# A change to a kernel

A Trainium2 kernel in Tile for eight cores. Each change is traced through the code before it is run; then its result is given, and at the end why.

## The inputs

From the reference program:

~~~python
D_MODEL = 1024
BATCH = 1
SEQ = 512
DEPTH = 2
LRU_WIDTH = D_MODEL
LRU_BLOCKS = 8
LRU_BLOCK = LRU_WIDTH // LRU_BLOCKS
CONV_WIDTH = 4
LRU_C = 8.0
FOX_HEADS = 16
FOX_HEAD_DIM = D_MODEL // FOX_HEADS
FOX_WIDTH = FOX_HEADS * FOX_HEAD_DIM
FOX_BLOCK = 128
MLSTM_HEADS = 8
MLSTM_HEAD_DIM = D_MODEL // MLSTM_HEADS
MLSTM_WIDTH = MLSTM_HEADS * MLSTM_HEAD_DIM
MLSTM_CHUNK = 64
N_BRANCHES = 3
PEER_HEADS = 8
PEER_TOPK = 16
N_KEYS = 128
N_EXPERTS = N_KEYS * N_KEYS
PEER_QDIM = 256
PEER_HALF = PEER_QDIM // 2
PEER_BLOCK = 64
NORM_EPS = 1e-6
IN_SIZES = (LRU_WIDTH, 3 * FOX_WIDTH, FOX_HEADS, 3 * MLSTM_WIDTH, 2 * MLSTM_HEADS, MLSTM_WIDTH, N_BRANCHES * D_MODEL)
IN_COLS = LRU_WIDTH + 3 * FOX_WIDTH + FOX_HEADS + 3 * MLSTM_WIDTH + 2 * MLSTM_HEADS + MLSTM_WIDTH + N_BRANCHES * D_MODEL
kernel_name = 'hybrid_rglru_fox_mlstm_peer'
~~~

The reference program's inputs, by name, type and shape, before any split over the cores:

~~~text
x: bfloat16 [1, 512, 1024]
norm1_w: bfloat16 [2, 1024]
w_in: bfloat16 [2, 1024, 11296]
lru_conv_w: bfloat16 [2, 4, 1024]
lru_conv_b: bfloat16 [2, 1024]
lru_wa: bfloat16 [2, 8, 128, 128]
lru_ba: bfloat16 [2, 1024]
lru_wx: bfloat16 [2, 8, 128, 128]
lru_bx: bfloat16 [2, 1024]
lru_lambda: bfloat16 [2, 1024]
fox_fgate_b: bfloat16 [2, 16]
mlstm_igate_b: bfloat16 [2, 8]
mlstm_fgate_b: bfloat16 [2, 8]
mlstm_norm_w: bfloat16 [2, 1024]
merge_gate_b: bfloat16 [2, 3072]
w_br_lru: bfloat16 [2, 1024, 1024]
w_br_fox: bfloat16 [2, 1024, 1024]
w_br_mlstm: bfloat16 [2, 1024, 1024]
w_out: bfloat16 [2, 1024, 1024]
norm2_w: bfloat16 [2, 1024]
peer_wq: bfloat16 [2, 1024, 2048]
peer_subkeys1: bfloat16 [2, 128, 128]
peer_subkeys2: bfloat16 [2, 128, 128]
peer_u: bfloat16 [2, 16384, 1024]
peer_v: bfloat16 [2, 16384, 1024]
final_norm_w: bfloat16 [1024]
~~~

## The kernel

This version passes the check below. Parts that the changes do not touch are left out, as marked.

~~~python
from contextlib import ExitStack
import concourse.bass as bass
from concourse import mybir
from concourse.kernels.custom_comms.mesh import tile_mesh_allgather_device, tile_mesh_alltoall_device
BF = mybir.dt.bfloat16
F16 = mybir.dt.float16
F32 = mybir.dt.float32
U32 = mybir.dt.uint32
ALU = mybir.AluOpType
AF = mybir.ActivationFunctionType
AX = mybir.AxisListType
G8 = [list(range(8))]
EPS = 1e-6
NEG = -3.0e38
C3 = ("core_a", "core_b", "hbm")
def input_shard_spec():
    return {
        "lru_conv_w": (None, None, C3),
        "lru_conv_b": (None, C3),
        "lru_wa": (None, C3, None, None),
        "lru_ba": (None, C3),
        "lru_wx": (None, C3, None, None),
# ... lines 23 to 31 left out
def kernel(tc, ins, outs):
    nc = tc.nc
    V, A, PE, GP, SP = nc.vector, nc.scalar, nc.tensor, nc.gpsimd, nc.sync
    pid = SP.partition_id()
    pidv = V.partition_id()
    NLE, EXPT, GELU = "natural_log_exp_and_others", "exp_and_others", "gelu_apprx_tanh_and_others"
    HF = [slice(0, 32), slice(32, 64)]
    with (
        tc.sbuf_pool(name="const", bufs=1) as cp,
        tc.sbuf_pool(name="wts", bufs=1) as wp,
        tc.sbuf_pool(name="act", bufs=1) as ap_,
        tc.psum_pool(name="ps", bufs=4) as pp,
        tc.manual_schedule(engines={mybir.EngineType.PE, mybir.EngineType.Activation}),
    ):
        def mm_ps(name, dt=F32):
            return pp.tile([128, 512 if dt == F32 else 1024], dt, name=name, tag="mm")
        def sm_ps(name, dt=F32):
            return pp.tile([128, 512 if dt == F32 else 1024], dt, name=name, tag="sm")
        TWO = ("E1", "P", "PT")
        def tl(name, shape, dt, tag):
            return ap_.tile(list(shape), dt, name=name, tag=tag, bufs=2 if tag in TWO else 1)
        def big(name, shape=(128, 8, 1024), dt=BF):
            return wp.tile(list(shape), dt, name=name, tag="big", bufs=5)
        def after(dma, inst):
            tc.add_manual_dep(dma.ins, inst.ins.name,
                              mybir.DependencyInfo(mybir.DependencyClass.Sync, mybir.DependencyReason.SCHED_ONLY),
                              reason="order")
        def preload(s):
            A.preload_act_table_set(s)
        preload(NLE)
        xin = big("xin", (128, 2, 4, 1024), BF)
        x_sb = xin[:, 0]
        xs = xin[:, 1].bitcast(F16)
        for i in range(4):
            SP.dma_start(out=x_sb[:, i, :], in_=ins["x"][0, i * 128:(i + 1) * 128, :])
        xo = tl("xo", [64, 1024], BF, "Et")
        for h in range(2):
            SP.dma_start(out=xo[HF[h], :], in_=ins["x"][0, bass.ds(256 * h + pid * 32, 32), :])
        rows = cp.tile([128, 128], BF, name="rows")
        V.memset(rows[:], 0.0)
# ... lines 72 to 74 left out
        SEG = dict(lru=0, fq=1024, fk=2048, fv=3072, mq=4112, mk=5136, mv=6160, mo=7200,
                   g0=8224, g1=9248, g2=10272)
        WO = {s: i * 128 for i, s in enumerate(("lru", "fq", "fk", "mq", "mk", "mo", "g0", "g1", "g2", "fv", "mv", "g"))}
        def load_win(l):
            wt = wp.tile([128, 8 * 1568], BF, name=f"win{l}", tag="win")
# ... lines 80 to 85 left out
            wgl = cp.tile([128, 8, 32], BF, name=f"wgl{l}", tag="wgl")
            def ld(s):
                SP.dma_start(out=v[s], in_=wl[:, :, bass.ds(SEG[s] + pid * 128, 128)])
# ... lines 89 to 110 left out
        gbb = cp.tile([128, 2], BF, name="gbb")
# ... lines 112 to 118 left out
        identh = cp.tile([128, 128], F16, name="identh")
        identb = cp.tile([128, 128], BF, name="identb")
        identf = cp.tile([128, 128], F32, name="identf")
# ... lines 122 to 125 left out
        onesb = cp.tile([128, 128], BF, name="onesb")
        V.memset(onesb[:], 1.0)
        maskb = cp.tile([128, 128], F16, name="maskb")
# ... lines 129 to 131 left out
        mask01 = cp.tile([128, 128], F16, name="mask01")
# ... lines 133 to 135 left out
        iota = cp.tile([128, 128], F16, name="iota")
        GP.iota(iota[:], pattern=[[1, 128]], base=0, channel_multiplier=0,
                allow_small_or_imprecise_dtypes=True)
        sel = cp.tile([128, 16, 8, 16], F16, name="sel")
# ... lines 140 to 142 left out
        self_ = cp.tile([128, 3, 128], F32, name="selrows")
# ... lines 144 to 148 left out
        selcol = cp.tile([128, 2], F32, name="selcol")
# ... lines 150 to 153 left out
        one11 = cp.tile([128, 1], F32, name="one11")
        V.memset(one11[:], 1.0)
        epsc = cp.tile([128, 1], F32, name="epsc")
        V.memset(epsc[:], EPS)
        tiny = cp.tile([128, 1], F32, name="tiny")
        V.memset(tiny[:], 1e-37)
        ones256 = onesb[:, 0:1].broadcast_to([128, 256])
        PTV = (0, 2, 3)
        def bass_pair(t, base):
            return [t[:, base:base + 128], t[:, base + 256:base + 384]]
        ssq = cp.tile([128, 12], F32, name="ssq")
# ... lines 165 to 175 left out
        cols = cp.tile([128, 128], F32, name="cols")
# ... lines 177 to 196 left out
        gb = cp.tile([128, 2], F32, name="gb")
        V.tensor_copy(gb[:], gbb[:])
        half = cp.tile([128, 16], F32, name="half")
# ... lines 200 to 206 left out
        lamt = cp.tile([128, 12], F32, name="lamt")
# ... lines 208 to 213 left out
        kk = cp.tile([128, 4], F32, name="kk")
        V.tensor_scalar(kk[:, 0:2], lamt[:, 8:10], 4.0, None, ALU.mult)
        V.tensor_scalar(kk[:, 2:4], lamt[:, 8:10], -4.0, None, ALU.mult)
        tsel = cp.tile([128, 16], F32, name="tsel")
        V.tensor_reduce(tsel[:], sel[:, :, :, 0], axis=AX.X, op=ALU.add)
        tselh = cp.tile([128, 16], F16, name="tselh")
        V.tensor_copy(tselh[:], tsel[:])
        hmask = cp.tile([128, 8], F32, name="hmask")
        V.tensor_reduce(hmask[:], sel[:, :, :, 0].rearrange("p t h -> p h t"), axis=AX.X, op=ALU.add)
        xT = cp.tile([128, 8, 64], F32, name="xT")
        def own_x():
            xop = sm_ps("xop", BF)
            for k in range(8):
                PE.transpose(xop[:, k * 64:(k + 1) * 64], xo[:, k * 128:(k + 1) * 128], identb[0:64, 0:64])
            V.tensor_copy(xT[:].rearrange("p k t -> p (k t)"), xop[:, 0:512])
        class Rms:
            def __init__(self, wcol, out, sl=slice(0, 64)):
                self.wcol, self.out, self.sl, self.n = wcol, out, sl, sl.stop - sl.start
            def pre(self):
                n, sl = self.n, self.sl
                self.sq = tl("sq", [128, 8, 64], BF, "mhh")
                A.activation(self.sq[:, :, 0:n], xT[:, :, sl], AF.Square)
                self.xw = tl("xw", [128, 8, 64], F32, "mh")
                V.tensor_tensor(self.xw[:, :, 0:n], xT[:, :, sl], self.wcol.unsqueeze(2).broadcast_to([128, 8, n]),
                                ALU.mult)
            def mm(self):
                n = self.n
                ps = sm_ps("rms")
                for k in range(8):
                    PE.matmul(ps[:, 0:n], lhsT=onesb[:], rhs=self.sq[:, k, 0:n], start=(k == 0), stop=(k == 7))
                rs = tl("rs", [128, 2, 64], F32, "rs")
                A.activation(rs[:, 0, 0:n], ps[:, 0:n], AF.Ln, bias=epsc[:], scale=1.0 / 1024)
                A.activation(rs[:, 1, 0:n], rs[:, 0, 0:n], AF.Exp, scale=-0.5)
                V.tensor_tensor(self.out, self.xw[:, :, 0:n], rs[:, 1:2, 0:n].broadcast_to([128, 8, n]), ALU.mult)
        UT = wp.tile([128, 16, 8, 128], BF, name="UT")
        def load_u(l, i):
            return SP.dma_start(out=UT[:, i].rearrange("p k e -> p (k e)"),
                                in_=ins["peer_u"][l][i * 128:(i + 1) * 128, :])
        class Ustream:
            def __init__(self):
                self.i = 0
            def go(self, n):
                for _ in range(n):
                    i = self.i
                    if i >= 16:
                        return
                    utp = mm_ps("utp", BF)
                    for k in range(8):
                        PE.transpose(utp[:, k * 128:(k + 1) * 128], UT[:, i, k, :], identb[:])
                    (V.tensor_copy if i % 2 == 0 else A.copy)(UT[:, i].rearrange("p k e -> p (k e)"), utp[:])
                    self.i += 1
        class Mixer:
            def __init__(self, l, w, xnT):
                self.l, self.w, self.xnT = l, w, xnT
                self.first = None
                self.scr = big(f"scr{l}", (128, 4096), F32)
                self.grow = self.scr[:, 0:2048].rearrange("p (j t) -> p j t", j=4)
                self.gz = self.grow[:, 1, :]
                self.lr = self.grow
                self.negc = self.scr[:, 2048:3072].rearrange("p (j t) -> p j t", j=2)
                self.Mb = self.scr[:, 3072:3584]
                self.og = self.scr[:, 3584:4096]
                self.zp = tl("zp", [128, 515], F32, "zp")
                V.memset(self.zp[:, 0:3], 0.0)
                self.lrx = tl("lrx", [128, 512], F32, "lrx")
                self.fqT = tl("fqT", [128, 512], F16, "fqT")
                self.fkT = tl("fkT", [128, 512], F16, "fkT")
                self.mqT = tl("mqT", [128, 512], F16, "mqT")
                self.mkT = tl("mkT", [128, 512], F16, "mkT")
                self.vx = tl("vx", [128, 4, 257], F16, "vx")
                V.memset(self.vx[:, :, 256:257], 1.0)
                self.xc = tl("xc", [128, 512], F32, "xc")
                self.xch = tl("xch", [128, 512], F16, "E1")
                self.yb = tl("yb", [128, 4, 128], F16, "E1")
                self.snd = tl("snd", [128, 8, 6, 64], F16, "A8")
                self.fst = tl("fst", [128, 4, 3, 2], F32, "fst")
                self.ss = tl("ss", [128, 2, 512], F32, "D4")
                self.col = tl("col", [128, 4, 5], F32, "col")
                self.Em = tl("Em", [128, 1280], F16, "C4")
                self.mst = tl("mst", [128, 4, 12], F32, "mst")
                self.mh = None
                self.mr = tl("mr", [128, 8], F32, "mr")
                self.mhh = None
                self.P, self.PT, self.sp, self.op = {}, {}, {}, {}
            def proj(self, seg, h):
                ps = mm_ps("proj")
                for k in range(8):
                    m = PE.matmul(ps[:, 0:256], lhsT=self.w[seg][:, k, :], rhs=self.xnT[:, k, 256 * h:256 * h + 256],
                                  start=(k == 0), stop=(k == 7))
                    if h == 1 and self.first is None:
                        self.first = m
                return ps[:, 0:256]
            def hs(self, h):
                return slice(256 * h, 256 * h + 256)
            def p_lru(self, h):
                A.copy(self.zp[:, 3 + 256 * h:259 + 256 * h], self.proj("lru", h))
            def p_g(self, h):
                A.activation(self.gz[:, self.hs(h)], self.proj("g", h), AF.Identity, bias=gb[:, self.l:self.l + 1])
            def p_fq(self, h):
                A.activation(self.fqT[:, self.hs(h)], self.proj("fq", h), AF.Copy, scale=0.125)
            def p_fk(self, h):
                V.tensor_copy(self.fkT[:, self.hs(h)], self.proj("fk", h))
            def p_mq(self, h):
                A.activation(self.mqT[:, self.hs(h)], self.proj("mq", h), AF.Copy, scale=128.0 ** -0.5)
            def p_mk(self, h):
                V.tensor_copy(self.mkT[:, self.hs(h)], self.proj("mk", h))
            def p_v(self, i):
                vps = mm_ps("vps")
                for k in range(8):
                    PE.matmul(vps[:, 0:256], lhsT=self.xnT[:, k, i * 128:(i + 1) * 128], rhs=self.w["v"][:, k, :],
                              start=(k == 0), stop=(k == 7))
                V.tensor_copy(self.vx[:, i, 0:256], vps[:, 0:256])
            def slot(self, s, h):
                return self.snd[:, :, s, HF[h]]
            def tok(self, apx):
                return apx.rearrange("p (r j) -> p r j", r=8)
            def p_gate(self, b, h):
                A.activation(self.slot(3 + b, h), self.tok(self.proj(f"g{b}", h)), AF.Tanh, bias=hgb(self.l, b), scale=0.5)
            def p_og(self, h):
                og = self.og[:, self.hs(h)]
                A.activation(og, self.proj("mo", h), AF.Tanh, scale=0.5)
                V.tensor_scalar(og, og, 1.0, hnw(self.l), ALU.add, ALU.mult)
            def g_chain(self, h):
                g, hs = self.grow, self.hs(h)
                gz = self.gz[:, hs]
                t = self.og[:, hs]
                A.activation(t, gz, AF.Abs)
                A.activation(t, t, AF.Exp, scale=-1.0)
                A.activation(t, t, AF.Ln, bias=one11[:])
                V.scalar_tensor_tensor(t, gz, 0.0, t, ALU.min, ALU.subtract)
                V.tensor_tensor_scan(g[:, 3, hs], ones256, t, 0.0 if h == 0 else g[:, 3, 255:256], ALU.mult, ALU.add)
            def g_fix(self, h):
                hs = self.hs(h)
                V.tensor_copy(self.grow[96:97, 3, hs], self.gz[96:97, hs])
            def conv(self, h):
                l, zp, hs = self.l, self.zp, self.hs(h)
                xc = self.xc[:, hs]
                o = 256 * h
                V.tensor_scalar(xc, zp[:, 3 + o:259 + o], cw(l, 3), cvec(0, l), ALU.mult, ALU.add)
                for k in range(3):
                    V.scalar_tensor_tensor(xc, zp[:, k + o:k + o + 256], cw(l, k), xc, ALU.mult, ALU.add)
            def lru_gates(self, h):
                hs = self.hs(h)
                A.copy(self.xch[:, hs], self.xc[:, hs])
                rp = self.rp = mm_ps("rp")
                PE.matmul(rp[:, 0:256], lhsT=self.w["wa"], rhs=self.xch[:, hs], start=True, stop=True)
                PE.matmul(rp[:, 256:512], lhsT=self.w["wx"], rhs=self.xch[:, hs], start=True, stop=True)
            def lru_act(self, h):
                l, hs, lr, rp = self.l, self.hs(h), self.lr, self.rp
                t3, l0, l1, l2 = self.lrx[:, hs], lr[:, 0, hs], lr[:, 1, hs], lr[:, 2, hs]
                A.activation(l0, rp[:, 0:256], AF.Tanh, bias=hba(l), scale=0.5)
                A.activation(l1, rp[:, 256:512], AF.Tanh, bias=hbx(l), scale=0.5)
                A.activation(l2, l0, AF.Exp, bias=kk[:, 2 + l:3 + l], scale=kk[:, 2 + l:3 + l])
                A.activation(l0, l0, AF.Tanh, bias=kk[:, l:l + 1], scale=kk[:, l:l + 1])
                V.tensor_tensor(t3, l2, l2, ALU.mult)
                V.scalar_tensor_tensor(t3, t3, 1.0, l0, ALU.add, ALU.mult)
                V.scalar_tensor_tensor(l1, l1, 1.0, self.xc[:, hs], ALU.add, ALU.mult)
            def lru_end(self, h):
                hs, lr, t3 = self.hs(h), self.lr, self.lrx[:, self.hs(h)]
                A.activation(t3, t3, AF.Ln, bias=tiny[:])
                A.activation(t3, t3, AF.Exp, scale=0.5)
                V.scalar_tensor_tensor(lr[:, 1, hs], lr[:, 1, hs], 0.5, t3, ALU.mult, ALU.mult)
                V.tensor_tensor_scan(lr[:, 0, hs], lr[:, 2, hs], lr[:, 1, hs], 0.0 if h == 0 else lr[:, 0, 255:256],
                                     ALU.mult, ALU.add)
            def lru_out(self, h):
                A.copy(self.slot(0, h), self.tok(self.lr[:, 0, self.hs(h)]))
            def m_eps(self, h):
                hs = self.hs(h)
                eps_ = sm_ps("eps_")
                PE.matmul(eps_[:, 0:256], lhsT=self_[:, 2, :], rhs=self.grow[:, 3, hs], start=True, stop=True)
                V.tensor_tensor_scan(self.Mb[:, hs], ones256, eps_[:, 0:256], 0.0 if h == 0 else self.Mb[:, 255:256],
                                     ALU.mult, ALU.max)
            def m_col(self, h):
                colp = sm_ps("colp")
                for jj in range(2):
                    j = 2 * h + jj
                    PE.matmul(colp[:, 4 * jj:4 * jj + 2], lhsT=self.grow[:, 3, j * 128:(j + 1) * 128], rhs=selcol[:],
                              start=True, stop=True)
                    PE.matmul(colp[:, 4 * jj + 2:4 * jj + 3], lhsT=self.Mb[0:1, j * 128:(j + 1) * 128], rhs=one11[0:1, :],
                              start=True, stop=True)
                c = self.col[:, 2 * h:2 * h + 2, :]
                V.tensor_copy(c[:, :, 0:3], colp[:, 0:8].rearrange("p (j x) -> p j x", j=2)[:, :, 0:3])
                V.tensor_tensor(c[:, :, 3], c[:, :, 1], c[:, :, 2], ALU.add)
                A.activation(c[:, :, 4], c[:, :, 3], AF.Exp, scale=-1.0)
            EB = {0: [(0, [(0, 0, 0), (1, 1, 256)], 384)],
                  1: [(384, [(0, 2, 0), (1, 2, 256)], 512), (896, [(2, 2, 0), (3, 3, 256)], 384)]}
            def epos(self, j, i):
                for base, blks, _ in self.EB[i // 2]:
                    for jj, q0, o in blks:
                        if jj == j:
                            return base + o + (i - q0) * 128
            def m_sp(self, h):
                for gi, (base, blks, n) in enumerate(self.EB[h]):
                    sp = self.sp[gi] = sm_ps("sp")
                    for j, q0, o in blks:
                        w = (2 * h + 2 - q0) * 128
                        PE.matmul(sp[:, o:o + w], lhsT=self.mkT[:, j * 128:(j + 1) * 128],
                                  rhs=self.mqT[:, q0 * 128:q0 * 128 + w], start=True, stop=True)
            def m_E(self, h):
                for gi, (base, blks, n) in enumerate(self.EB[h]):
                    Et = tl("Et", [128, 512], F32, "Et")
                    for j, q0, o in blks:
                        w = (2 * h + 2 - q0) * 128
                        A.activation(Et[:, o:o + w], self.Mb[:, q0 * 128:q0 * 128 + w], AF.Exp,
                                     bias=self.col[:, j, 0:1], scale=-1.0)
                    E = self.Em[:, base:base + n]
                    V.scalar_tensor_tensor(E, Et[:, 0:n], 1.0, self.sp[gi][:, 0:n], ALU.min, ALU.mult)
                    if h == 0 or gi == 1:
                        d = bass_pair(self.Em, base)
                        for x in d:
                            V.tensor_tensor(x, x, mask01[:], ALU.mult)
            def m_nps(self, h):
                if self.mh is None:
                    self.mh = tl("mh", [128, 4, 128], F32, "mh")
                mst, mh = self.mst, self.mh
                nps = sm_ps("nps")
                for ii in range(2):
                    i = 2 * h + ii
                    for j in range(i + 1):
                        e = self.epos(j, i)
                        PE.matmul(nps[:, 129 * ii:129 * ii + 129], lhsT=self.Em[:, e:e + 128], rhs=self.vx[:, j, 128:257],
                                  start=(j == 0), stop=(j == i))
                n3 = nps[:, 0:258].rearrange("p (i c) -> p i c", i=2)
                m2 = mst[:, 2 * h:2 * h + 2, :]
                V.scalar_tensor_tensor(m2[:, :, 1], n3[:, :, 128], -1.0, self.col[:, 2 * h:2 * h + 2, 4], ALU.mult, ALU.max)
                V.tensor_tensor(m2[:, :, 0], n3[:, :, 128], m2[:, :, 1], ALU.max)
                V.reciprocal(m2[:, :, 1], m2[:, :, 0])
                V.tensor_tensor(mh[:, 2 * h:2 * h + 2, :], n3[:, :, 0:128], m2[:, :, 1:2].broadcast_to([128, 2, 128]), ALU.mult)
                for i in (2 * h, 2 * h + 1):
                    V.bn_stats(mst[:, i, 2:8], mh[:, i, :])
                    V.bn_aggr(mst[:, i, 8:10], mst[:, i, 2:8])
            def m_ln(self, h):
                mst, mh, mr = self.mst, self.mh, self.mr
                A.activation(mr[:, 2 * h:2 * h + 2], mst[:, 2 * h:2 * h + 2, 9], AF.Ln, bias=epsc[:])
                A.activation(mr[:, 4 + 2 * h:6 + 2 * h], mr[:, 2 * h:2 * h + 2], AF.Exp, scale=-0.5)
                if self.mhh is None:
                    self.mhh = tl("mhh", [128, 4, 128], F16, "mhh")
                for i in (2 * h, 2 * h + 1):
                    V.tensor_scalar(self.mhh[:, i, :], mh[:, i, :], mst[:, i, 8:9], mr[:, 4 + i:5 + i],
                                    ALU.subtract, ALU.mult)
            def m_out(self, h):
                mtp = sm_ps("mtp", F16)
                for i in range(2):
                    PE.transpose(mtp[:, i * 128:(i + 1) * 128], self.mhh[:, 2 * h + i, :], identh[:])
                V.tensor_tensor(self.slot(2, h), self.tok(mtp[:, 0:256]), self.tok(self.og[:, self.hs(h)]), ALU.mult)
            def f_negc(self, h):
                hs = self.hs(h)
                ncp = sm_ps("ncp")
                for x in range(2):
                    PE.matmul(ncp[:, 256 * x:256 * x + 256], lhsT=self_[:, x, :], rhs=self.grow[:, 3, hs], start=True, stop=True)
                A.copy(self.negc[:, :, hs], ncp[:].rearrange("p (x t) -> p x t", x=2))
            def f_S(self, qt):
                n = (qt + 1) * 128
                fst = self.fst[:, qt]
                for x in range(2):
                    S = mm_ps("S")
                    hp = slice(64 * x, 64 * x + 64)
                    PE.matmul(S[:, 0:n], lhsT=self.fqT[hp, qt * 128:n], rhs=self.fkT[hp, 0:n], start=True, stop=False)
                    PE.matmul(S[:, n - 128:n], lhsT=identh[:], rhs=maskb[:], start=False, stop=True)
                    V.tensor_tensor_reduce(self.ss[:, x, 0:n], S[:, 0:n], self.negc[:, x, 0:n], 1.0, NEG, ALU.add, ALU.max,
                                           fst[:, 0, x:x + 1])
                V.tensor_scalar(fst[:, 1, :], fst[:, 0, :], -1.0, None, ALU.mult)
            def f_E(self, qt):
                n = (qt + 1) * 128
                fst = self.fst[:, qt]
                P = self.P[qt] = tl("P", [128, 2, 512], F16, "P")
                for x in range(2):
                    A.activation(P[:, x, 0:n], self.ss[:, x, 0:n], AF.Exp, bias=fst[:, 1, x:x + 1],
                                 accum_out=fst[:, 2, x:x + 1])
                V.reciprocal(fst[:, 0, :], fst[:, 2, :])
            def f_T(self, qt):
                n = (qt + 1) * 128
                ptp = sm_ps("ptp", F16)
                for x in range(2):
                    for j in range(qt + 1):
                        PE.transpose(ptp[:, x * n + j * 128:x * n + (j + 1) * 128], self.P[qt][:, x, j * 128:(j + 1) * 128],
                                     identh[:])
                PT = self.PT[qt] = tl("PT", [128, 1024], F16, "PT")
                (V.tensor_copy if qt in PTV else A.copy)(PT[:, 0:2 * n], ptp[:, 0:2 * n])
            def f_O(self, qt):
                n = (qt + 1) * 128
                op = sm_ps("op")
                for x in range(2):
                    for j in range(qt + 1):
                        PE.matmul(op[:, 64 * x:64 * x + 64], lhsT=self.PT[qt][:, x * n + j * 128:x * n + (j + 1) * 128],
                                  rhs=self.vx[:, j, 64 * x:64 * x + 64], start=(j == 0), stop=(j == qt))
                V.tensor_tensor(self.yb[:, qt, :].rearrange("p (x d) -> p x d", x=2),
                                op[:, 0:128].rearrange("p (x d) -> p x d", x=2),
                                self.fst[:, qt, 0, :].unsqueeze(2).broadcast_to([128, 2, 64]), ALU.mult)
            def f_Y(self, qt):
                ytp = sm_ps("ytp", F16)
                PE.transpose(ytp[:, 0:128], self.yb[:, qt, :], identh[:])
                r0 = 4 * (qt % 2)
                V.tensor_copy(self.snd[:, r0:r0 + 4, 1, HF[qt // 2]], ytp[:, 0:128].rearrange("p (r j) -> p r j", r=4))
            def half(self, h, us, hook1=None, hook2=None):
                q0, q1 = 2 * h, 2 * h + 1
                self.p_g(h)
                self.p_lru(h)
                self.p_fq(h)
                self.g_chain(h)
                self.conv(h)
                self.p_fk(h)
                self.g_fix(h)
                self.p_v(2 * h)
                self.p_v(2 * h + 1)
                self.m_eps(h)
                self.f_negc(h)
                self.p_mq(h)
                if hook1:
                    hook1()
                self.p_mk(h)
                self.lru_gates(h)
                self.f_S(q0)
                self.m_col(h)
                if hook2:
                    hook2()
                preload(EXPT)
                self.f_E(q0)
                self.lru_act(h)
                self.m_sp(h)
                self.f_S(q1)
                self.p_og(h)
                self.f_T(q0)
                self.m_E(h)
                self.p_gate(0, h)
                self.f_E(q1)
                self.f_O(q0)
                self.p_gate(1, h)
                self.f_T(q1)
                self.m_nps(h)
                self.p_gate(2, h)
                self.f_Y(q0)
                preload(NLE)
                self.lru_end(h)
                self.f_O(q1)
                us.go(1)
                self.m_ln(h)
                self.f_Y(q1)
                us.go(1)
                self.m_out(h)
                self.lru_out(h)
        class Vphase:
            def __init__(self, l, act, wrc, vt):
                self.l, self.act, self.wrc, self.vt = l, act, wrc, vt
            def coef(self, hh):
                for i4 in range(4):
                    s4 = slice(4 * i4, 4 * i4 + 4)
                    wv_ = self.wrc[hh][:, :, s4, :].rearrange("p r i t -> p i r t")
                    V.tensor_tensor(wv_, self.act[:].rearrange("p i (r t) -> p i r t", r=8)[:, s4, :, HF[hh]],
                                    wv_, ALU.mult)
                self.ysn = tl("ysn", [128, 8, 8, 32], F16, "D4")
            def k(self, hh, k):
                vp = mm_ps("vp")
                for i in range(16):
                    PE.matmul(vp[:, 0:256], lhsT=self.vt[i // 8][:, i % 8, k * 128:(k + 1) * 128],
                              rhs=self.wrc[hh][:, :, i, :], start=(i == 0), stop=(i == 15))
                (V.tensor_copy if k % 2 == 0 else A.copy)(
                    self.ysn[:, :, k, :], vp[:, 0:256].rearrange("p (r t) -> p r t", r=8))
            def send(self):
                self.yrc = tl("yrc", [128, 8, 8, 32], F16, "C4")
                tile_mesh_alltoall_device(tc, self.yrc[:].rearrange("p r k t -> p r (k t)"),
                                          self.ysn[:].rearrange("p r k t -> p r (k t)"), replica_groups=G8)
            def red(self, hh):
                yp = sm_ps("yp")
                for r in range(8):
                    PE.matmul(yp[:, 0:256], lhsT=identh[:], rhs=self.yrc[:, r].rearrange("p k t -> p (k t)"),
                              start=(r == 0), stop=(r == 7))
                V.tensor_tensor(xT[:, :, HF[hh]], xT[:, :, HF[hh]],
                                yp[:, 0:256].rearrange("p (k t) -> p k t", k=8), ALU.add)
        def final_half(hh, rms, fT):
            ob = tl("ob", [32, 1024], BF, "Et")
            for j in range(2):
                fp = sm_ps("fp")
                for k in range(4):
                    PE.transpose(fp[0:32, k * 128:(k + 1) * 128], fT[:, 4 * j + k, :], identf[:])
                (V.tensor_copy if j == 0 else A.copy)(ob[:, j * 512:(j + 1) * 512], fp[0:32, :])
            og_ = big(f"og{hh}", (32, 8, 1024))
            tile_mesh_allgather_device(tc, og_[:], ob[:], "R p f -> S p R f", replica_groups=G8)
            SP.dma_start(out=outs[0][0, 256 * hh:256 * hh + 256, :].rearrange("(r t) d -> t r d", r=8), in_=og_[:])
        own_x()
        def load_merge(l, dep):
            wbr = []
            for nme in ("w_br_lru", "w_br_fox", "w_br_mlstm", "w_out"):
                t = big(f"{nme}_{l}")
                for q in range(4):
                    d = SP.dma_start(out=t[:, 2 * q:2 * q + 2, :],
                                     in_=ins[nme][l].rearrange("(k p) c -> p k c", p=128)[:, 2 * q:2 * q + 2, :])
                    if dep is not None:
                        after(d, dep)
                wbr.append(t)
            return wbr[:3], wbr[3]
        class Nofill:
            @staticmethod
            def go(n):
                pass
        mix = Mixer(0, w_cur, xnT)
        us_next = Ustream()
        for l in range(2):
            w = w_cur
            us = us_next
            if l == 0:
                wbr, wo = load_merge(0, None)
                mix.half(0, Nofill)
                mix.half(1, Nofill)
            else:
                mix.half(1, us)
                wbr, wo = load_merge(1, mix.first)
            rcvb = big(f"rcv{l}", (128, 4096), F32)
            rcv = rcvb[:, 0:1536].bitcast(F16).rearrange("p (r s t) -> p r s t", r=8, s=6)
            tile_mesh_alltoall_device(tc, rcv.rearrange("p r s t -> p r (s t)"),
                                      mix.snd[:].rearrange("p r s t -> p r (s t)"), replica_groups=G8)
            subn = tl("subn", [128, 2, 128], BF, "subn")
            SP.dma_start(out=subn[:, 0, :], in_=ins["peer_subkeys1"][l])
            SP.dma_start(out=subn[:, 1, :], in_=ins["peer_subkeys2"][l])
            subT = tl("subT", [128, 2, 128], BF, "subT")
            sbp = sm_ps("sbp", BF)
            for j in range(2):
                PE.transpose(sbp[:, j * 128:(j + 1) * 128], subn[:, j, :], identb[:])
            V.tensor_copy(subT[:].rearrange("p j n -> p (j n)"), sbp[:, 0:256])
            wq = [wp.tile([128, 8, 1024], BF, name=f"wq0_{l}", tag="win"), big(f"wq1_{l}")]
            for hf in range(2):
                for q in range(4):
                    SP.dma_start(out=wq[hf][:, 2 * q:2 * q + 2, :],
                                 in_=ins["peer_wq"][l].rearrange("(k p) c -> p k c", p=128)[
                                     :, 2 * q:2 * q + 2, hf * 1024:(hf + 1) * 1024])
            if l == 0:
                for i in range(3):
                    load_u(0, i)
            us.go(0 if l == 0 else 8)
            mT = tl("mT", [128, 8, 64], F16, "mT")
            macc = rcvb[:, 1536:3072].rearrange("p (b j t) -> p b j t", b=3, j=8)
            for b in range(3):
                mp = mm_ps("mp")
                for j in range(8):
                    for k in range(8):
                        PE.matmul(mp[:, j * 64:(j + 1) * 64], lhsT=wbr[b][:, k, j * 128:(j + 1) * 128],
                                  rhs=rcv[:, k, b, :], start=(k == 0), stop=(k == 7))
                V.scalar_tensor_tensor(macc[:, b], rcv[:, :, 3 + b, :], 1.0, mp[:].rearrange("p (j t) -> p j t", j=8),
                                       ALU.add, ALU.mult)
                if b == 1:
                    V.tensor_tensor(macc[:, 0], macc[:, 0], macc[:, 1], ALU.add)
            V.tensor_tensor(mT[:], macc[:, 0], macc[:, 2], ALU.add)
            us.go(0 if l == 0 else 2)
            xp = mm_ps("xp")
            for j in range(8):
                for k in range(8):
                    PE.matmul(xp[:, j * 64:(j + 1) * 64], lhsT=wo[:, k, j * 128:(j + 1) * 128], rhs=mT[:, k, :],
                              start=(k == 0), stop=(k == 7))
            V.scalar_tensor_tensor(xT[:].rearrange("p k t -> p (k t)"), xp[:], 0.5,
                                   xT[:].rearrange("p k t -> p (k t)"), ALU.mult, ALU.add)
            hown = tl("hown", [128, 8, 64], F16, "hown")
            r2 = Rms(n2(l), hown[:])
            r2.pre()
            us.go(1 if l == 0 else 2)
            r2.mm()
            us.go(0 if l == 0 else 16)
            hnT = tl(f"hnT{l}", [128, 8, 512], F16, "xnT")
            tile_mesh_allgather_device(tc, hnT[:].rearrange("p k (r t) -> p k r t", r=8), hown[:],
                                       "R p k t -> S p k R t", replica_groups=G8)
            qT = tl("qT", [128, 2, 4, 16, 8], F16, "zp")
            qps = [sm_ps("qp"), sm_ps("qp")]
            for hw in range(2):
                for hf in range(2):
                    for h in range(4 * hw, 4 * hw + 4):
                        c = (h % 4) * 256 + hf * 128
                        for k in range(8):
                            PE.matmul(qps[hf][:, h * 64:(h + 1) * 64], lhsT=wq[hw][:, k, c:c + 128],
                                      rhs=hown[:, k, :], start=(k == 0), stop=(k == 7))
            sps = [sm_ps("s1p"), sm_ps("s2p")]
            for hf in range(2):
                (V.tensor_copy if hf == 0 else A.copy)(
                    qT[:, hf], qps[hf][:].rearrange("p (h t T) -> p T t h", h=8, T=4))
            for hf in range(2):
                for T in range(4):
                    PE.matmul(sps[hf][:, T * 128:(T + 1) * 128], lhsT=qT[:, hf, T].rearrange("p t h -> p (t h)"),
                              rhs=subT[:, hf, :], start=True, stop=True)
            vsrc = ins["peer_v"][l].rearrange("(i p) d -> p i d", p=128)
            act = big(f"act{l}", (128, 16, 512), F16)
            wrb = big(f"wr{l}", (128, 2, 8, 16, 32), F16)
# ... lines 693 to 717 left out
            for T in range(4):
# ... lines 719 to 721 left out
                V.max(ct[:, T, 8:16], cr[:])
            b16 = lambda a: a.broadcast_to([128, 4, 16])
            sm = tl("sm", [128, 8, 4, 16], F32, "mh")
            z = tl("z", [128, 8, 4], F32, "z")
# ... lines 726 to 730 left out
            V.tensor_tensor(z[:, 2, :], z[:, 2, :], sm[:, 0, :, 15], ALU.subtract)
            V.tensor_tensor(z[:, 4, :], ct[:, :, 15], v2[:, :, 0], ALU.subtract)
            V.scalar_tensor_tensor(z[:, 5, :], z[:, 2, :], -(2.0 ** -19), z[:, 4, :], ALU.mult, ALU.add)
            V.tensor_tensor(sm[:, 5], b16(z[:, 5, :].unsqueeze(2)), v1[:], ALU.subtract)
            V.tensor_scalar(sm[:, 5], sm[:, 5], 1.0, None, ALU.min)
            sc = tl("sc", [128, 4, 128], F32, "Et")
            V.tensor_tensor(sc[:], sps[1][:].rearrange("p (T n) -> p T n", T=4),
                            v2[:, :, 0:1].broadcast_to([128, 4, 128]), ALU.subtract)
            def u_tile(i):
                if l == 0 and us.i <= i + 1:
                    us.go(i + 2 - us.i)
                up = mm_ps("up")
                for k in range(8):
                    m = PE.matmul(up[:], lhsT=UT[:, i, k, :], rhs=hnT[:, k, :], start=(k == 0), stop=(k == 7))
                if i == 0:
                    if l == 0:
                        for ii in range(3, 16):
                            after(load_u(0, ii), m)
                    for j in range(2):
                        for q in range(4):
                            after(SP.dma_start(out=vt[j][:, 2 * q:2 * q + 2, :],
                                               in_=vsrc[:, 8 * j + 2 * q:8 * j + 2 * q + 2, :]), m)
                A.activation(act[:, i, :], up[:], AF.Gelu_apprx_tanh)
            preload(GELU)
            ui = 0
            while ui < 6:
                u_tile(ui)
                ui += 1
            preload(NLE)
            ehl = tl("ehl", [128, 2, 4, 128], F16, "xc")
            A.activation(sm[:, 1], sm[:, 0], AF.Exp)
# ... lines 762 to 764 left out
            A.activation(ehl[:, 0], sc[:], AF.Copy, scale=4096.0)
            preload(GELU)
            V.tensor_reduce(z[:, 0, :], sm[:, 1], axis=AX.X, op=ALU.add)
            V.reciprocal(z[:, 1, :], z[:, 0, :])
# ... lines 769 to 771 left out
            V.scalar_tensor_tensor(ehl[:, 1], sc[:], 4096.0, ehl[:, 0], ALU.mult, ALU.subtract)
            zz = tl("zz", [128, 4096], mybir.dt.uint8, "C4")
            zq = zz[:, 0:2048].bitcast(F32).rearrange("p (T n) -> p T n", T=4)
            zh = zz[:, 2048:4096].bitcast(F16).rearrange("p (j T n) -> p j T n", j=2, T=4)
# ... lines 776 to 807 left out
            def w_mm(t, pa):
                hh, tt = t // 8, t % 8
                if tt == 0:
                    wsn[hh] = tl(f"wsn{hh}", [128, 8, 16, 8, 4], F16, "A8")
                wps = sm_ps("wps")
                for T in range(4):
                    PE.matmul(wps[:, T * 128:(T + 1) * 128], lhsT=pa[0][:, T, :], rhs=pa[1][:, T, :], start=True, stop=True)
                A.copy(wsn[hh][:, :, :, tt, :].rearrange("p c i T -> p (c i) T"),
                       wps[:].rearrange("p (T ci) -> p ci T", T=4))
                if tt == 7:
                    tile_mesh_alltoall_device(tc, wrc[hh].rearrange("p r i t -> p r (i t)"),
                                              wsn[hh][:].rearrange("p c i t T -> p c (i t T)"), replica_groups=G8)
# ... lines 820 to 863 left out
            if l == 0:
                xnT = tl("xnT1", [128, 8, 512], F16, "xnT")
                def ag(h):
                    tile_mesh_allgather_device(
                        tc, xnT[:, :, 256 * h:256 * h + 256].rearrange("p k (r t) -> p k r t", r=8), xown[:, :, HF[h]],
                        "R p k t -> S p k R t", replica_groups=G8)
                ag(0)
            else:
                vph.k(1, 4)
                final_half(0, rr[0], fTs[0])
            for k in range(4 if l == 0 else 5, 8):
                vph.k(1, k)
            vph.send()
            if l == 0:
                us_next = Ustream()
                mix = Mixer(1, w_cur, xnT)
                def redb():
                    vph.red(1)
                    rr[1].pre()
                def rmsb():
                    rr[1].mm()
                    ag(1)
                mix.half(0, us_next, redb, rmsb)
            else:
                vph.red(1)
                rr[1].pre()
                rr[1].mm()
                final_half(1, rr[1], fTs[1])
~~~

## The check

Each version is built for the chip and then run in the instruction-level simulator with its race detector on. The run must end, and the outputs must be finite and agree with the reference within bounds. A version can fail by a data race, a semaphore race, a deadlock, NaN or inf, wrong values, a read of memory that it has not written, or a refusal by the build. The simulator fills memory that was never written with NaN and refuses most reads of bytes that still belong to an earlier tile. Tile gives a tile its slot at its first write; tiles of one tag take their slots in the order in which the code first writes them, while other ready work may be reordered; a deadlock over slots is found when the kernel is built.

## Change 1, to the kernel above

~~~diff
--- before.py
+++ after.py
@@ -41,7 +41,7 @@
         tc.sbuf_pool(name="wts", bufs=1) as wp,
         tc.sbuf_pool(name="act", bufs=1) as ap_,
         tc.psum_pool(name="ps", bufs=4) as pp,
-        tc.manual_schedule(engines={mybir.EngineType.PE, mybir.EngineType.Activation}),
+        tc.manual_schedule(engines={mybir.EngineType.PE, mybir.EngineType.Activation, mybir.EngineType.SP}),
     ):
         def mm_ps(name, dt=F32):
             return pp.tile([128, 512 if dt == F32 else 1024], dt, name=name, tag="mm")
@@ -505,53 +505,99 @@
                 PE.transpose(ytp[:, 0:128], self.yb[:, qt, :], identh[:])
                 r0 = 4 * (qt % 2)
                 V.tensor_copy(self.snd[:, r0:r0 + 4, 1, HF[qt // 2]], ytp[:, 0:128].rearrange("p (r j) -> p r j", r=4))
-            def half(self, h, us, hook1=None, hook2=None):
-                q0, q1 = 2 * h, 2 * h + 1
-                self.p_g(h)
-                self.p_lru(h)
-                self.p_fq(h)
-                self.g_chain(h)
-                self.conv(h)
-                self.p_fk(h)
-                self.g_fix(h)
-                self.p_v(2 * h)
-                self.p_v(2 * h + 1)
-                self.m_eps(h)
-                self.f_negc(h)
-                self.p_mq(h)
-                if hook1:
-                    hook1()
-                self.p_mk(h)
-                self.lru_gates(h)
-                self.f_S(q0)
-                self.m_col(h)
-                if hook2:
-                    hook2()
+            def part1(self, hook1, hook2):
+                early = self.l == 0
+                self.p_g(0)
+                self.p_lru(0)
+                hook1()
+                if early:
+                    self.p_g(1)
+                self.p_fq(0)
+                self.g_chain(0)
+                self.conv(0)
+                self.p_fk(0)
+                hook2()
+                if early:
+                    self.g_chain(1)
+                self.g_fix(0)
+                self.p_v(0)
+                self.p_v(1)
+                self.m_eps(0)
+                self.f_negc(0)
+                self.p_mq(0)
+                self.p_mk(0)
+                self.lru_gates(0)
+                self.f_S(0)
+                self.m_col(0)
+                self.m_sp(0)
                 preload(EXPT)
-                self.f_E(q0)
-                self.lru_act(h)
-                self.m_sp(h)
-                self.f_S(q1)
-                self.p_og(h)
-                self.f_T(q0)
-                self.m_E(h)
-                self.p_gate(0, h)
-                self.f_E(q1)
-                self.f_O(q0)
-                self.p_gate(1, h)
-                self.f_T(q1)
-                self.m_nps(h)
-                self.p_gate(2, h)
-                self.f_Y(q0)
+                self.f_E(0)
+                self.f_S(1)
+                self.lru_act(0)
+                self.p_og(0)
+                self.f_E(1)
+                self.m_E(0)
+                self.f_T(0)
+                self.p_gate(0, 0)
+            def part2(self, us):
+                early = self.l == 0
+                if not early:
+                    self.p_g(1)
+                self.p_lru(1)
+                self.f_T(1)
+                self.f_O(0)
+                self.p_gate(1, 0)
+                self.m_nps(0)
+                self.p_gate(2, 0)
                 preload(NLE)
-                self.lru_end(h)
-                self.f_O(q1)
+                if not early:
+                    self.g_chain(1)
+                self.f_Y(0)
+                self.f_O(1)
+                self.conv(1)
+                self.p_fq(1)
+                self.g_fix(1)
+                self.lru_end(0)
+                self.f_Y(1)
+                self.p_fk(1)
+                self.m_ln(0)
+                self.p_v(2)
+                self.p_v(3)
+                self.m_eps(1)
+                self.f_negc(1)
+                self.p_mq(1)
+                self.m_out(0)
+                self.lru_out(0)
+                self.p_mk(1)
+                self.lru_gates(1)
+                self.f_S(2)
+                self.m_col(1)
+                self.m_sp(1)
+                preload(EXPT)
+                self.f_E(2)
+                self.f_S(3)
+                self.lru_act(1)
+                self.p_og(1)
+                self.f_E(3)
+                self.m_E(1)
+                self.f_T(2)
+                self.p_gate(0, 1)
+                self.f_T(3)
+                self.f_O(2)
+                self.p_gate(1, 1)
+                self.m_nps(1)
+                self.p_gate(2, 1)
+                preload(NLE)
+                self.lru_end(1)
+                self.f_Y(2)
+                self.f_O(3)
                 us.go(1)
-                self.m_ln(h)
-                self.f_Y(q1)
+                self.m_ln(1)
+                self.f_Y(3)
                 us.go(1)
-                self.m_out(h)
-                self.lru_out(h)
+                self.lru_out(1)
+                us.go(1)
+                self.m_out(1)
         class Vphase:
             def __init__(self, l, act, wrc, vt):
                 self.l, self.act, self.wrc, self.vt = l, act, wrc, vt
@@ -602,10 +648,6 @@
                         after(d, dep)
                 wbr.append(t)
             return wbr[:3], wbr[3]
-        class Nofill:
-            @staticmethod
-            def go(n):
-                pass
         mix = Mixer(0, w_cur, xnT)
         us_next = Ustream()
         for l in range(2):
@@ -613,10 +655,12 @@
             us = us_next
             if l == 0:
                 wbr, wo = load_merge(0, None)
-                mix.half(0, Nofill)
-                mix.half(1, Nofill)
+                for i in range(16):
+                    load_u(0, i)
+                mix.part1(lambda: None, lambda: None)
+                mix.part2(us)
             else:
-                mix.half(1, us)
+                mix.part2(us)
                 wbr, wo = load_merge(1, mix.first)
             rcvb = big(f"rcv{l}", (128, 4096), F32)
             rcv = rcvb[:, 0:1536].bitcast(F16).rearrange("p (r s t) -> p r s t", r=8, s=6)
@@ -631,29 +675,27 @@
                 PE.transpose(sbp[:, j * 128:(j + 1) * 128], subn[:, j, :], identb[:])
             V.tensor_copy(subT[:].rearrange("p j n -> p (j n)"), sbp[:, 0:256])
             wq = [wp.tile([128, 8, 1024], BF, name=f"wq0_{l}", tag="win"), big(f"wq1_{l}")]
-            for hf in range(2):
-                for q in range(4):
-                    SP.dma_start(out=wq[hf][:, 2 * q:2 * q + 2, :],
-                                 in_=ins["peer_wq"][l].rearrange("(k p) c -> p k c", p=128)[
-                                     :, 2 * q:2 * q + 2, hf * 1024:(hf + 1) * 1024])
-            if l == 0:
-                for i in range(3):
-                    load_u(0, i)
-            us.go(0 if l == 0 else 8)
+            us.go(8)
             mT = tl("mT", [128, 8, 64], F16, "mT")
             macc = rcvb[:, 1536:3072].rearrange("p (b j t) -> p b j t", b=3, j=8)
             for b in range(3):
                 mp = mm_ps("mp")
                 for j in range(8):
                     for k in range(8):
-                        PE.matmul(mp[:, j * 64:(j + 1) * 64], lhsT=wbr[b][:, k, j * 128:(j + 1) * 128],
-                                  rhs=rcv[:, k, b, :], start=(k == 0), stop=(k == 7))
+                        m = PE.matmul(mp[:, j * 64:(j + 1) * 64], lhsT=wbr[b][:, k, j * 128:(j + 1) * 128],
+                                      rhs=rcv[:, k, b, :], start=(k == 0), stop=(k == 7))
+                        if b == 0 and j == 0 and k == 0:
+                            for hf in range(2):
+                                for q in range(4):
+                                    after(SP.dma_start(out=wq[hf][:, 2 * q:2 * q + 2, :],
+                                                       in_=ins["peer_wq"][l].rearrange("(k p) c -> p k c", p=128)[
+                                                           :, 2 * q:2 * q + 2, hf * 1024:(hf + 1) * 1024]), m)
                 V.scalar_tensor_tensor(macc[:, b], rcv[:, :, 3 + b, :], 1.0, mp[:].rearrange("p (j t) -> p j t", j=8),
                                        ALU.add, ALU.mult)
                 if b == 1:
                     V.tensor_tensor(macc[:, 0], macc[:, 0], macc[:, 1], ALU.add)
             V.tensor_tensor(mT[:], macc[:, 0], macc[:, 2], ALU.add)
-            us.go(0 if l == 0 else 2)
+            us.go(2)
             xp = mm_ps("xp")
             for j in range(8):
                 for k in range(8):
@@ -664,9 +706,9 @@
             hown = tl("hown", [128, 8, 64], F16, "hown")
             r2 = Rms(n2(l), hown[:])
             r2.pre()
-            us.go(1 if l == 0 else 2)
+            us.go(1)
             r2.mm()
-            us.go(0 if l == 0 else 16)
+            us.go(16)
             hnT = tl(f"hnT{l}", [128, 8, 512], F16, "xnT")
             tile_mesh_allgather_device(tc, hnT[:].rearrange("p k (r t) -> p k r t", r=8), hown[:],
                                        "R p k t -> S p k R t", replica_groups=G8)
@@ -737,15 +779,10 @@
             V.tensor_tensor(sc[:], sps[1][:].rearrange("p (T n) -> p T n", T=4),
                             v2[:, :, 0:1].broadcast_to([128, 4, 128]), ALU.subtract)
             def u_tile(i):
-                if l == 0 and us.i <= i + 1:
-                    us.go(i + 2 - us.i)
                 up = mm_ps("up")
                 for k in range(8):
                     m = PE.matmul(up[:], lhsT=UT[:, i, k, :], rhs=hnT[:, k, :], start=(k == 0), stop=(k == 7))
                 if i == 0:
-                    if l == 0:
-                        for ii in range(3, 16):
-                            after(load_u(0, ii), m)
                     for j in range(2):
                         for q in range(4):
                             after(SP.dma_start(out=vt[j][:, 2 * q:2 * q + 2, :],
@@ -883,7 +920,7 @@
                 def rmsb():
                     rr[1].mm()
                     ag(1)
-                mix.half(0, us_next, redb, rmsb)
+                mix.part1(redb, rmsb)
             else:
                 vph.red(1)
                 rr[1].pre()
~~~

### Trace

1. The diff, hunk by hunk.
 - Hunk 1 adds SP to `manual_schedule`, so SP's DMAs keep code order.
 - Hunk 2 replaces `half` by `part1` and `part2`. It touches `scr` (`grow`, `gz`, `Mb`, `og`, `negc`), PSUM tags `mm` and `sm` (4 banks each), and tags P, PT, D4, C4, Et, mh, mhh and A8.
 - Hunk 3 drops `Nofill`.
 - Hunk 4 issues all 16 `load_u(0, i)` before `part1`.
 - Hunk 5 moves the `wq` loads behind the first merge matmul `m` and makes `us.go` counts equal for both layers.
 - Hunk 6 changes two more counts.
 - Hunk 7 removes loads and transposes from `u_tile`.
 - Hunk 8 calls `part1(redb, rmsb)`.

2. Is every stage still called for both halves? `part1` holds p_g, p_lru, p_fq, g_chain, conv, p_fk, g_fix, p_v(0,1), m_eps, f_negc, p_mq, p_mk, lru_gates, f_S(0,1), m_col, m_sp, f_E(0,1), lru_act, p_og, m_E, f_T(0) and p_gate(0,0). `part2` supplies the rest of half 0: f_T(1), f_O(0,1), p_gate(1,0), p_gate(2,0), m_nps, f_Y(0,1), lru_end, m_ln, m_out and lru_out. It then has the whole of half 1. `p_g(1)` and `g_chain(1)` run once in either layer, selected by `early`. All six slots of `snd` are written in both halves, so the exchange reads nothing unwritten.

3. Does early `g_chain(1)` break the shared `grow`? `gz` is `grow[:, 1]`, and `lru_act(0)` overwrites `lr[:, 1, 0:256]`. The early `gz` half is columns 256 to 511, which nothing in half 0 writes. `g_fix(1)` copies row 96 from those columns before `lru_act(1)` overwrites them. The scratch `t` is `og[:, 256:512]`; `p_og(0)` writes columns 0 to 255 and `p_og(1)` comes later.

4. The scan of `g_chain(1)` starts from `g[:, 3, 255:256]`, and in layer 0 this now precedes `g_fix(0)`. Does the seed change a result? `g_fix(0)` alters only partition 96, so only row 96 has another seed, and `g_fix(1)` overwrites row 96 of half 1 before `m_eps(1)` and `f_negc(1)` read it. Other rows keep their seed.

5. Carried values of the other chains. `lru_end(1)` needs `lr[:, 0, 255:256]`, written by `lru_end(0)` earlier in `part2`; `lru_act(1)` writes only columns from 256. `conv(1)` reads `zp` columns 256 to 514; `p_lru(0)` gives up to 258 and `p_lru(1)` the rest, ahead of it. `m_eps(1)` reads `Mb` column 255 from `m_eps(0)`. `self.rp` is replaced by `lru_gates(1)` after `lru_act(0)` has consumed it. `self.sp[0]` is replaced in `m_sp(1)` after `m_E(0)`.

6. `ss` is one buffer for all query tiles. The order is f_S(0), f_E(0), f_S(1), f_E(1), then f_S(2), f_E(2), f_S(3), f_E(3), so each read precedes the next overwrite in code and Tile orders them. P has two slots: P2 needs P0, freed by `f_T(0)`; P3 needs P1, freed by `f_T(1)` at the start of `part2`. PT has two: `f_T(3)` now precedes `f_O(2)`, which looks tight, yet PT2 took PT0 (freed by `f_O(0)`) and PT3 takes PT1 (freed by `f_O(1)`). Both frees are earlier on PE.

7. PSUM slots under fixed PE and Activation order. In `part1`, `rp` is held while f_S(0) takes two `mm` banks and f_S(1) the fourth; its second tile waits for the reduce of the first S on VectorE, which needs `negc`, copied earlier. The reduces of f_S(1) wait for `f_E(0)`, which Activation reaches before `lru_act(0)`. `p_og(0)` then gets a freed bank. On `sm`, colp, one sp and then ptp are three at most. In half 1 there are two sp tiles, then ptp tiles after `m_E(1)`; the second `Et` waits for VectorE's read of the first, whose sp is already computed. No ring of waits forms.

8. Hooks in layer 1. `redb` reads `yrc` (C4) before `m_E(0)` first writes `Em` in C4. `ysn` (D4) is read by the send before `f_S(0)` writes `ss`. `sq` and `xw` (mhh, mh) are consumed in `rmsb`, before `m_nps(0)` and `m_ln(0)` take those tags. `ag(1)` fills `xnT[:, :, 256:512]`; with `early` false the first read of it is `p_g(1)` in `part2`. `Ln` and `Exp` of `rmsb` come ahead of `preload(EXPT)`. Activation sets elsewhere: `lru_end` and `m_ln` follow `preload(NLE)`, as does layer 1's `g_chain(1)`; Tanh gates follow EXPT.

9. `mix.first` for layer 1 is set by `p_g(1)` in `part2`, before `load_merge(1, mix.first)`, so it is not None.

10. U transposes: `part2` does 3, then 8, 2, 1 and `go(16)` the last 2, which makes 16 in both layers, all before `u_tile(0)`. In layer 0 each tile has been loaded by the 16 early `load_u` calls, so removing the lazy `go` leaves no untransposed tile. UT is one tile with no competitor in its tag. Layer 1's loads stand in left-out lines.

11. The `wq` loads with SP in order: can they lock? At that point `big` holds three merge weights, `wo` and `rcv0`. `scr0` took the slot of `xin`, and `rcv0` the slot of `scr0` after `snd` was complete. `wq1_0` therefore needs `wbr[0]` to be released, and its first write stands in code after only the first of 64 matmuls reading `wbr[0]`. SP stops there. PE's other 63 matmuls depend on `rcv` and `wbr[0]`, both loaded by earlier SP items or the exchange, and on none behind the stop. PE finishes b=0, the slot frees and SP goes on. `wq0` takes `win`, whose last readers are in `part2`. `m` itself waits for no wq byte. Layer 1 has the same layout with `scr1` and `rcv1`.

12. Other SP items in code order: `subn` comes before wq, and the vt loads wait for `m` of `u_tile(0)`, which needs `hnT` and UT. vt slots come from the merge weights, freed by then. `load_merge(1)` stands behind all of `part2`, and its slots come from layer 0 tiles already read. Output DMAs wait on gathers with nothing they need queued behind. `load_win(1)` and er_mm are left out and not judged. The `wq` element ranges are unchanged: k pairs 0 to 7 and halves of 1024 columns.

13. Weighing: no printed line yields a wrong operand, an unwritten read or a circular wait. The riskiest new access is the first write of `wq1` in the slot of `wbr[0]` while SP is in order; the matmuls of b=0, independent of anything behind it on SP, close it. The residual risk lies in SP's fixed order through left-out loads. The forecast is a pass.

Verdict before the run: it passes the check (chance of passing: 80 in 100).

### Result

The version passed the check.

## Why change 1 passed

A near version produced NaN or inf:

~~~text
concourse.bass_interp.WorkerFailure: Worker process crashed during simulation: 1 (exit code 1), 2 (exit code 1), 3 (exit code 1), 4 (exit code 1), 5 (exit code 1), 6 (exit code 1), 7 (exit code 1), 8 (exit code 1)
Worker 1 raised bass_rust.NonfiniteError: ptp_543 has 1358 nonfinite elements, 4.144287109375%
(The other workers' errors are in this exception's `raised`, and on stderr.)
~~~

From that version to this one:

~~~diff
--- before.py
+++ after.py
@@ -530,8 +530,8 @@
                 self.f_S(0)
                 self.m_col(0)
-                self.f_S(1)
                 self.m_sp(0)
                 preload(EXPT)
                 self.f_E(0)
+                self.f_S(1)
                 self.lru_act(0)
                 self.p_og(0)
@@ -573,8 +573,8 @@
                 self.f_S(2)
                 self.m_col(1)
-                self.f_S(3)
                 self.m_sp(1)
                 preload(EXPT)
                 self.f_E(2)
+                self.f_S(3)
                 self.lru_act(1)
                 self.p_og(1)
~~~

The place most easily broken is `self.ss`, one `tl("ss", [128, 2, 512], F32, "D4")` shared by all four query tiles. `f_S(qt)` writes `self.ss[:, x, 0:n]` and `f_E(qt)` reads it, with the row maximum kept apart in `fst[:, qt]`. The passing lines put `self.f_E(0)` before `self.f_S(1)` and `self.f_E(2)` before `self.f_S(3)`, so each tile is read before it is overwritten.

In the near version `self.f_S(1)` stood ahead of `self.f_E(0)`. Tile kept that code order, so there was no race: `f_E(0)` read tile 1's scores in columns 0 to 127, with tile 0's negated maximum as bias. Nothing then bounds the exponent at 0, and `P` is F16, so large values become inf.

The message fits tile 0. 1358 elements at 4.144287109375% make 32768, which is 128 × 256, and `f_T(0)` fills `2 * n` = 256 columns of `ptp`. The overflow inside `f_E(0)` is likely; the message names only `ptp_543`. The `f_S(3)` pair has the same form, but the message shows nothing of it, so its own effect is not known.

The deciding rule comes from the code: a single buffer holds only its last write in code order.

On a chip. No chip run of this version is shown, and a pass in the simulator leaves that open.

The trace in hindsight. The forecast was right. Step 6 decided it: it set out f_S(0), f_E(0), f_S(1), f_E(1) and f_S(2), f_E(2), f_S(3), f_E(3) on the single `ss`, exactly the order that the near version lacked. Recounted: 3 + 8 + 2 + 1 transposed U tiles leave 2 of 16 for `go(16)`, and the first merge branch has 8 × 8 = 64 matmuls, 63 after `m`.

Step 7 rightly adds that the reduces of f_S(1) wait for `f_E(0)`. The pass settles the doubt about SP's fixed order and the `wq` loads. The statement in step 12 that the vt slots come from the merge weights rests on left-out lines. Step 13 called the `wq1` slot riskiest, whereas the near run shows `ss` was at least as fragile.

To carry over. When stages of a pipeline are reordered around a single-buffered tile, list each write and read of it in the new code order and check that every consumer comes before the next producer. Tile orders the accesses as written, so a swapped pair gives wrong data and no race.
